# Two-stream transformer layers, a mixed recurrent block and a routed mixture of experts

A Trainium2 kernel in Tile, and a series of changes to it. Each change is traced through the code, then its result is given.

The activations stay in `res`, feature-major: 128 features on the partitions, eight chunks `k`, and 256 tokens along the free dimension. Two layers and a third block run first, after which a router ranks tokens per expert and `gather` builds each expert group's 128 input columns chunk by chunk on PE, with ACT and DVE applying scale and shift. The loop over eight groups `q` streams weights through the `raw` tiles, reads the chunks `XG`, and adds the weighted expert outputs back into `res` through `scatter_matrix`. While group `q` is multiplied, `ahead` makes the chunks of group `q + 1`; those of group 0 lie in the two halves of `acc2`, later ones in the nine places of `ring`. Tile derives the semaphore waits that the data needs and the slot releases from the recorded reads and writes, and the last pass transposes `res` to tokens, which are normalised and stored after the loop.

## The inputs

The reference program's inputs, by name, type and shape:

~~~text
x: float32 [1, 256, 1024]
c: float32 [1, 1024]
ctx: float32 [1, 256, 1024]
c_ctx: float32 [1024]
w_ada: float32 [2, 1024, 6144]
b_ada: float32 [2, 6144]
g_mix: float32 [2, 1024]
g_ffn: float32 [2, 1024]
w_in: float32 [2, 1024, 1280]
q_gain: float32 [2, 64]
k_gain: float32 [2, 64]
w_pool: float32 [2, 4, 64, 64]
pool_scale: float32 [2, 256]
w_four: float32 [2, 4, 64, 64]
w_out: float32 [2, 1024, 1024]
w_gate_up: float32 [2, 1024, 5632]
w_down: float32 [2, 2816, 1024]
c_2: float32 [1, 1024]
positions_2: int32 [1, 256]
w_ada_2: float32 [1, 1024, 6144]
b_ada_2: float32 [1, 6144]
norm1_g_2: float32 [1, 1024]
w_in_2: float32 [1, 1024, 3592]
b_gate_2: float32 [1, 8]
conv_w_2: float32 [1, 4, 1024]
conv_b_2: float32 [1, 1024]
attn_out_g_2: float32 [1, 512]
mlstm_out_g_2: float32 [1, 512]
w_out_2: float32 [1, 1024, 1024]
norm2_g_2: float32 [1, 1024]
w_rg_2: float32 [1, 1024, 4]
b_rg_2: float32 [1, 4]
w_re_2: float32 [1, 1024, 32]
b_re_2: float32 [1, 32]
w1_2: float32 [1, 32, 1024, 512]
w3_2: float32 [1, 32, 1024, 512]
w2_2: float32 [1, 32, 512, 1024]
norm_f_g_2: float32 [1024]
~~~

## The kernel

This version passes the check below. Parts that the changes do not touch are left out, as marked.

~~~python
import math
from contextlib import ExitStack
from itertools import chain
import concourse.bass as bass
import concourse.tile as tile
from concourse import mybir
from concourse.bass import ds
from concourse._compat import with_exitstack
F32 = mybir.dt.float32
F32R = mybir.dt.float32r
I32 = mybir.dt.int32
AF = mybir.ActivationFunctionType
OP = mybir.AluOpType
AX = mybir.AxisListType
PSUM = bass.MemoryType.PSUM
D = 1024
KD = 8
FF = 22
FBLK = ((0, 8), (8, 7), (15, 7))
EPS = 1e-6
DEPTH = 2
CAP = 32
FILL = ((1, 1, 1, 1, 1, 1, 1), (0, 0, 0, 1, 0, 1, 1))
LATE = (2, 2)
EARLY, LAST, HP2, RING = 6, 7, 8, 9
SIDE = ((12, 1.7), (3, 0.6))
RATIO = (2.5, 4)
TWO_PI = (6.28125, 0.0019350051879882812, 3.019916050561733e-07)
INV_2PI = 0.15915494309189535
HALF_PI = 1.5707963267948966
PI_IN = 3.1415925
MAGIC = 12582912.0
COLS = {}
_n = 0
for _name, _w in (
# ... lines 36 to 40 left out
    + [(f"pool_scale{l}", 2) for l in range(DEPTH)]
    + [("b_ada2", 48), ("norm1_g", 8), ("norm2_g", 8), ("norm_f_g", 8), ("conv_w", 32), ("conv_b", 8),
       ("attn_g", 4), ("mlstm_g", 4), ("b_gate", 1), ("invf", 1), ("sign", 1)]
):
    COLS[_name] = (_n, _w)
    _n += _w
NCOLS = _n
@with_exitstack
def network(ctx: ExitStack, tc: tile.TileContext, a, out, dbg=None):
    nc = tc.nc
    PE, ACT, DVE, POOL = nc.tensor, nc.scalar, nc.vector, nc.gpsimd
    cst = ctx.enter_context(tc.tile_pool(name="cst", bufs=1))
    rawp = ctx.enter_context(tc.tile_pool(name="rawp", bufs=6))
    psum = ctx.enter_context(tc.tile_pool(name="psum", bufs=1, space=PSUM))
    def load(name, shape, dtype=F32):
        t = cst.tile(shape, dtype, name=name + "_sb", tag=name)
        nc.sync.dma_start(t, a[name])
        return t
    silu_c = load("cvec", [128, 2, KD, 32])
    cols = load("cols", [128, NCOLS])
    ident = load("ident", [128, 128])
    headsel = load("headsel", [128, 2])
    res = cst.tile([128, KD, 256], F32, name="res")
    def r_(k, s):
        return (res if s == 0 else resc)[:, k]
    onescol = cst.tile([128, 1], F32, name="onescol")
    POOL.memset(onescol, 1.0)
    mhalf = cst.tile([128, 16], F32, name="mhalf")
    POOL.memset(mhalf, -0.5)
    def col(name, i=0, n=None):
        o, w = COLS[name]
        return cols[:, o + i:o + i + (n or 1)]
    def colv(name):
        o, w = COLS[name]
        return cols[:, o:o + w]
    raws, turn = [(rawp, "raw")] * 6, [0]
    def more_raw(name, n):
        p = ctx.enter_context(tc.tile_pool(name=name, bufs=n, reuse_waits="tile"))
        t = turn[0] % len(raws)
        raws[:] = raws[t:] + raws[:t] + [(p, "raw")] * n
        turn[0] = 0
    def raw_load(src, n):
        pool, tag = raws[turn[0] % len(raws)]
        turn[0] += 1
        t = pool.tile([128, 2048], F32, name="raw", tag=tag)
        nc.sync.dma_start(t[:, :n], src)
        return t
    def psmm():
        return psum.tile([128, 512], F32, name="mm", tag="mm", bufs=3)
    def pstp():
        return psum.tile([128, 512], F32, name="tp", tag="tp", bufs=2)
    ACT.activation(silu_c, silu_c, AF.Silu)
    mod = [cst.tile([128, 48, 2], F32, name=f"mod{i}") for i in range(3)]
    POOL.memset(mod[2], 0.0)
    def ada(i, j, pool):
        finish(ada_steps(i, j, pool))
    def ada_steps(i, j, pool):
        ps = psum.tile([128, 512], F32, name="ada", tag="ada")
# ... lines 99 to 105 left out
        r = pool.tile([128, 512], F32, name="adar", tag="adar", bufs=1)
# ... lines 107 to 114 left out
    def ada_dve_steps(i, j, pool):
        nv = 2 if i < 2 else 1
        accs = [pool.tile([128, 512], F32, name=f"dv{c}", tag=f"dv{c}", bufs=1) for c in range(nv)]
# ... lines 118 to 134 left out
    def scale_half(t, i, sec, gname, h):
        s = slice(4 * h, 4 * h + 4)
        DVE.scalar_tensor_tensor(t[:, s], mod[i][:, 8 * sec + 4 * h:8 * sec + 4 * h + 4, :], 1.0,
                                 colv(gname)[:, s, None].to_broadcast([128, 4, 2]), op0=OP.add, op1=OP.mult)
    def scale_cols(i, sec, gname):
        t = cst.tile([128, KD, 2], F32, name="A", bufs=2)
        for h in range(2):
            scale_half(t, i, sec, gname, h)
        return t
    def split(p, raw, n):
        wh = p.wp.tile([128, 1024], F32R, name="wh", tag="wh")
        wl = p.wp.tile([128, 1024], F32R, name="wl", tag="wl")
        ACT.activation(wh[:, :n], raw, AF.Copy)
        p.count += 1
        eng = POOL if p.share and p.count % p.share == 0 else DVE
        eng.tensor_tensor(out=wl[:, :n], in0=raw, in1=wh[:, :n], op=OP.subtract)
        return wh, wl
# ... lines 152 to 163 left out
    def finish(steps):
        while True:
            try:
                next(steps)
            except StopIteration as e:
                return e.value
    def linear(*a, **k):
        return finish(linear_steps(*a, **k))
    def rstd(p, acc, n):
        nt = n // 128
        pt = pstp()
        for c in range(nt):
            PE.matmul(pt[:, c:c + 1], acc[:, 128 * c:128 * c + 128], onescol, start=True, stop=True)
        ms = p.wk.tile([128, 4], F32, name="ms")
        DVE.tensor_scalar(ms[:, :nt], pt[:, :nt], 1.0 / D, EPS, op0=OP.mult, op1=OP.add)
        rs = p.wk.tile([128, 4], F32, name="rs")
        POOL.tensor_tensor(out=rs[:, :nt], in0=ms[:, :nt], in1=mhalf[:, :nt], op=OP.pow)
        return rs
    def rstd_bc(p, acc, n):
        rs = rstd(p, acc, n)
        return rows(rs, n // 128)
    def rows(rs, nt):
        bc = pstp()
        for c in range(nt):
            PE.transpose(bc[:, 128 * c:128 * c + 128], rs[:, c:c + 1].to_broadcast([128, 128]), ident)
        return bc
    def sq_acc(p, acc, k, parts):
        c = slice(256 * parts[0], 256 * parts[-1] + 256)
        sq = acc if k == 0 else p.wk.tile([128, p.n], F32, name="sq", tag="sq", bufs=p.sq)
        for s in parts:
            ACT.activation(sq[:, 256 * s:256 * s + 256], r_(k, s), AF.Square)
        if k:
            DVE.tensor_tensor(out=acc[:, c], in0=acc[:, c], in1=sq[:, c], op=OP.add)
    def new_acc(p):
        return p.wk.tile([128, p.n], F32, name="acc", tag="acc", bufs=1)
    def htiles(p):
        return (p.hp.tile([128, p.n], F32R, name="hh", tag="hh"), p.hp.tile([128, p.n], F32R, name="hl", tag="hl"))
    def modulated(p, acc, n, A, i, sec, mid=None):
        bc = rstd_bc(p, acc, n)
        hh, hl = [], []
        for k in range(KD):
            if k == 4 and mid:
                mid()
            t = p.wk.tile([128, p.n], F32, name="t", tag="t")
# ... lines 208 to 217 left out
    def split_act(p, src, n, scale=None, dst=None):
        h1, h2 = dst or htiles(p)
        if scale is None:
            ACT.activation(h1[:, :n], src, AF.Copy)
            DVE.tensor_tensor(out=h2[:, :n], in0=src, in1=h1[:, :n], op=OP.subtract)
        else:
            ACT.activation(h1[:, :n], src, AF.Copy, scale=scale)
            DVE.scalar_tensor_tensor(h2[:, :n], src, scale, h1[:, :n], op0=OP.mult, op1=OP.subtract)
        return h1, h2
    rope2 = cst.tile([128, 2, 256], F32, name="rope2")
    acc2 = rope2[:, 1]
    def rope_tables(wk):
        ang = wk.tile([128, 2, 256], F32, name="ang", tag="p")
        kf = wk.tile([128, 256], F32, name="kf", tag="p")
# ... lines 232 to 248 left out
    def fill(p, n):
        for _ in range(n):
            if todo:
                ada(*todo.pop(0), p.wk)
# ... lines 253 to 255 left out
    with ExitStack() as b1:
        hp = b1.enter_context(tc.tile_pool(name="hp", bufs=8))
        ap_ = b1.enter_context(tc.tile_pool(name="actp", bufs=20))
        wp = b1.enter_context(tc.tile_pool(name="wp", bufs=3))
        wk = b1.enter_context(tc.tile_pool(name="wk", bufs=2))
        c1 = b1.enter_context(tc.tile_pool(name="c1", bufs=1))
        resc = c1.tile([128, KD, 256], F32, name="resc")
        def load1(name, shape, src=None):
            t = c1.tile(shape, F32, name=name + "_sb", tag=name)
            nc.sync.dma_start(t, a[name] if src is None else src)
            return t
# ... lines 267 to 275 left out
        A1 = cst.tile([128, KD, 2], F32, name="A", bufs=2)
        scale_half(A1, 0, 1, "g_mix0", 0)
        first = []
        def second():
            first.append(raw_load(a["w_in"][0, 0], 2048))
            fill(P1, 2)
            scale_half(A1, 0, 1, "g_mix0", 1)
        hh, hl = modulated(P1, acc, 512, A1, 0, 0, second)
        for l in range(DEPTH):
# ... lines 285 to 293 left out
            def project(i):
                if i % 2 == 0:
                    held[0] = first.pop() if first else raw_load(a["w_in"][l, i // 2], 2048)
                o = 1024 * (i % 2)
                return linear_steps(P1, held[0][:, o:o + 1024], KD, hh, hl, 512 if i < 2 else n)
            def head_norm(ps, m, gain):
                t = ap_.tile([128, 512], F32, name="qt", tag="a")
                sq = wk.tile([128, 512], F32, name="sq")
# ... lines 302 to 307 left out
                st = wk.tile([128, 2, 8], F32, name="st")
# ... lines 309 to 311 left out
            def head_norm2(t, st, m, gain, key=False):
                mc = m // 128
                stw = wk.tile([128, 4, 128], F32, name="stw", tag="sq")
# ... lines 315 to 321 left out
                sw = wk.tile([128, 256], F32, name="sw")
# ... lines 323 to 327 left out
            def stacked(t, m, key):
                S = [ap_.tile([128, 512], F32R, name=f"S{b}", tag="a") for b in range(2)]
                low = ap_.tile([128, 512], F32R, name="low", tag="a") if key else None
# ... lines 331 to 340 left out
            if l == 0:
# ... lines 342 to 345 left out
                upad = c1.tile([128, 2, 2, 272], F32, name="upad")
                POOL.memset(upad, 0.0)
            ps = finish(project(1))
            vT = ap_.tile([128, 512], F32, name="vT", tag="a")
# ... lines 350 to 353 left out
            vtok = ap_.tile([128, 512], F32, name="vtok", tag="a")
# ... lines 355 to 360 left out
            def softmax(p, sc, nt, nk):
                mx = wk.tile([128, 4, 2], F32, name="mx", bufs=4)
# ... lines 363 to 374 left out
            def score(o, i, b, qc, kc):
                q, r = qT[i][0][b], slice(64 * b, 64 * b + 64)
                PE.matmul(o, q[:, qc], kS[b][:, kc], start=True, stop=False)
                PE.matmul(o, q[r, qc], klow[r, kc], start=False, stop=True)
            def scores():
                return psum.tile([128, 512], F32, name="sc", tag="sc", bufs=2)
            def attend(i, s, b, t):
                sc = psum.tile([128, 512], F32, name="sc", tag="sc", bufs=2)
# ... lines 383 to 388 left out
                p = wk.tile([128, 512], F32, name="p")
# ... lines 390 to 392 left out
            def weigh(p, i, s, b, t):
                pt = pstp()
                if s == 0:
                    if t == 0:
                        PT[b] = [ap_.tile([128, 2, 256], F32, name="pT", tag="a") for _ in range(2)]
# ... lines 398 to 402 left out
                else:
                    PT[b] = [ap_.tile([128, 2, 256], F32, name="pT", tag="a")]
# ... lines 405 to 419 left out
                if s == ns - 1:
                    dst = [ap_.tile([128, 512], F32R, name="ma", tag="a") for _ in range(2)]
# ... lines 422 to 435 left out
            def pooling(z):
                U = upad[:, z]
                d = wk.tile([128, 2, 256], F32, name="pd", tag="t")
                for s in range(ns):
                    w = wk.tile([128, 2, 272], F32, name="pw", bufs=1)
# ... lines 441 to 452 left out
            def fourier(z):
                ab = [ap_.tile([128, 2, 256], F32, name="ab", tag="a") for _ in range(ns)]
# ... lines 455 to 468 left out
                ft = wk.tile([128, 512], F32, name="t")
# ... lines 470 to 474 left out
            def other():
                def modulation(step):
                    for _ in range(FILL[l][step]):
                        yield from ada_steps(*todo.pop(0), P1.wk)
                        yield
# ... lines 480 to 497 left out
                for i in range(8, 10):
                    ps = yield from project(i)
                    uf[i - 8] = t = ap_.tile([128, 512], F32, name="uf", tag="a")
# ... lines 501 to 534 left out
            def tick():
                nonlocal credit
                credit += SIDE[l][1]
                while credit >= 1:
                    credit -= 1
                    next(side, None)
# ... lines 541 to 543 left out
            for bi, (f0, fn) in enumerate(FBLK):
                ah, al = [], []
                for f in range(f0, f0 + fn):
# ... lines 547 to 549 left out
                    sg = wk.tile([128, 512], F32, name="sg", tag="t")
# ... lines 551 to 553 left out
                    h1 = ap_.tile([128, 512], F32R, name="ah", tag="a")
                    h2 = ap_.tile([128, 512], F32R, name="al", tag="a")
                    ACT.activation(h1[:, :n], sg[:, :n], AF.Copy)
                    DVE.tensor_tensor(out=h2[:, :n], in0=sg[:, :n], in1=h1[:, :n], op=OP.subtract)
                    ah.append(h1)
                    al.append(h2)
                    tick()
                for u in range(4):
                    w = fn * 128
                    raw = raw_load(a[f"w_dn{bi}"][l, u], 2 * w)
                    for e in range(2):
# ... lines 565 to 567 left out
                        for s in range(ns):
                            c = slice(256 * s, 256 * s + 256)
                            DVE.scalar_tensor_tensor(r_(k, s), ps[:, c], mod[l][:, 40 + k, s:s + 1], r_(k, s),
                                                     op0=OP.mult, op1=OP.add)
                        if bi == len(FBLK) - 1 and l == 0:
                            sq_acc(P1, acc, k, (0, 1))
            list(side)
    A1 = scale_cols(2, 1, "norm1_g")
    more_raw("rawp2", EARLY)
    spare = [m.rearrange("p j c -> p (j c)") for m in mod[:2]]
    rs2 = spare[0][:, 64:66]
    big = ctx.enter_context(tc.tile_pool(name="big", bufs=1))
    def eight(i, name):
        return big.tile([128, 2048], F32, name=name, tag=f"big{i}")
    with ExitStack() as b2:
        P2 = Pools()
        P2.hp = b2.enter_context(tc.tile_pool(name="hp2", bufs=HP2))
        P2.wp = b2.enter_context(tc.tile_pool(name="wp2", bufs=3))
        P2.wk = wk = b2.enter_context(tc.tile_pool(name="wk2", bufs=2))
        P2.n, P2.share = 256, 3
        c2 = b2.enter_context(tc.tile_pool(name="c2", bufs=1))
        qk_m = eight(0, "qk_m").rearrange("p (c t) -> p c t", t=256)
        vn = eight(1, "vn")
        v_m = vn[:, 0:1024].rearrange("p (t c) -> p t c", t=2)
        nraw = vn[:, 1024:2048].rearrange("p (c t) -> p c t", t=256)
        qk_a = eight(2, "qk_a").rearrange("p (c t) -> p c t", t=256)
        va = eight(3, "va")
        v_a = va[:, 0:1024].rearrange("p (t c) -> p t c", t=2)
        araw = va[:, 1024:2048].rearrange("p (c t) -> p c t", t=256)
        def load2(name, shape, src=None):
            t = c2.tile(shape, F32, name=name + "_sb", tag=name)
            nc.sync.dma_start(t, a[name] if src is None else src)
            return t
        acc = new_acc(P2)
        for k in range(KD):
            sq_acc(P2, acc, k, (0,))
        cmask = load2("cmask", [128, 384])
        tmask = load2("tmask", [128, 128])
        wgate = qk_a[:, 0:2].rearrange("p a b -> p (a b)")
        nc.sync.dma_start(wgate, a["wgate"])
        ones4 = onescol[0:4].to_broadcast([4, 128])
        hh, hl = modulated(P2, acc, 256, A1, 2, 0)
        fill(P2, 2)
        gw = split(P2, wgate, 512)
        pg = psmm()
        for k in range(KD):
            s = slice(64 * k, 64 * k + 64)
            for i, (w, h) in enumerate(((0, hh), (0, hl), (1, hh))):
                PE.matmul(pg[0:64, 0:256], gw[w][:, s], h[k], start=k == 0 and i == 0, stop=k == KD - 1 and i == 2)
# ... lines 617 to 630 left out
        s8 = c2.tile([128, 4, 8], F32, name="s8")
# ... lines 632 to 640 left out
        mc = c2.tile([128, 5, 4], F32, name="mcols")
        DVE.tensor_copy(mc, pc[:, 0:20].rearrange("p (a b) -> p a b", b=4))
        def pair(u):
            raw = raw_load(a["w_in2"][u], 2048)
            for e in range(2):
                yield 2 * u + e, linear(P2, raw[:, 1024 * e:1024 * e + 1024], KD, hh, hl, 256)
# ... lines 647 to 664 left out
        def conv(u):
            for i, ps in pair(u):
                up = wk.tile([128, 260], F32, name="up", tag="sq")
# ... lines 668 to 670 left out
                t = wk.tile([128, 256], F32, name="cv", tag="t")
# ... lines 672 to 675 left out
        def roped(u):
            for i, ps in pair(u):
                t = qk_a[:, i - 8]
                ACT.activation(t, ps[:, 0:256], AF.Copy)
                sw = wk.tile([128, 256], F32, name="sw")
                DVE.stream_shuffle(sw, t, [(x + 16) % 32 for x in range(32)])
                DVE.tensor_tensor(out=sw, in0=sw, in1=rope2[:, 1], op=OP.mult)
                DVE.tensor_tensor(out=t, in0=t, in1=rope2[:, 0], op=OP.mult)
                DVE.tensor_tensor(out=t, in0=t, in1=sw, op=OP.add)
        def gates_o(u):
            for i, ps in pair(u):
                ACT.activation(o_m[:, i - 16], ps[:, 0:256], AF.Tanh, scale=0.5)
                DVE.tensor_scalar(o_m[:, i - 16], o_m[:, i - 16], 0.5, 0.5, op0=OP.mult, op1=OP.add)
        em = c2.tile([128, 2, 4], F32, name="em")
        sds = [None] * 4
        ACT.activation(em, mc[:, 3:5], AF.Exp, scale=-1.0)
        def mlstm_scores(h):
            pb = pstp()
            PE.matmul(pb[:, 0:256], ident[0:4, h:h + 1].to_broadcast([4, 128]), Mt, start=True, stop=True)
            dm = wk.tile([128, 384], F32, name="dm", tag="p")
# ... lines 696 to 699 left out
            ps = psum.tile([128, 512], F32, name="sc", tag="sc", bufs=2)
            PE.matmul(ps[:, 0:256], qk_m[:, 4 + h, c0], qk_m[:, h], start=True, stop=True)
            PE.matmul(ps[:, 256:384], qk_m[:, 4 + h, c1_], qk_m[:, h, c1_], start=True, stop=True)
            sds[h] = sd = wk.tile([128, 384], F32, name="sd", tag="p0")
            DVE.scalar_tensor_tensor(sd, ps[:, 0:384], 128.0 ** -0.5, dm, op0=OP.mult, op1=OP.mult)
        def mlstm_sums(h):
            sd = sds[h]
            pn = psum.tile([128, 512], F32, name="ada", tag="ada")
# ... lines 708 to 716 left out
            sq = wk.tile([128, 256], F32, name="sq2", tag="sq")
# ... lines 718 to 730 left out
        def mlstm_out(h):
            bc = pstp()
            for t in range(2):
                PE.transpose(bc[:, 128 * t:128 * t + 128], s8[:, h, 4 + t:5 + t].to_broadcast([128, 128]), ident)
            hm = nraw[:, h]
            DVE.scalar_tensor_tensor(hm, hm, col("mlstm_g", h), bc[:, 0:256], op0=OP.mult, op1=OP.mult)
            DVE.tensor_tensor(out=hm, in0=hm, in1=o_m[:, h], op=OP.mult)
            yh[4 + h], yl[4 + h] = split_act(P2, hm, 256)
        rsum = c2.tile([128, 4, 4], F32, name="rsum")
        s16 = c2.tile([128, 4, 4], F32, name="s16")
        pos = [None] * 4
        def att_scores(i):
            pos[i] = [None] * 2
            for b in range(2):
                r = slice(64 * b, 64 * b + 64)
                sc = psum.tile([128, 512], F32, name="sc", tag="sc", bufs=2)
                PE.matmul(sc[:, 0:128], qk_a[r, i, 0:128], qk_a[r, 4 + i, 0:128], start=True, stop=True)
                PE.matmul(sc[:, 128:384], qk_a[r, i, 128:256], qk_a[r, 4 + i, 0:256], start=True, stop=True)
                pos[i][b] = p = wk.tile([128, 384], F32, name="p", tag=f"p{b}")
                DVE.tensor_tensor(out=p, in0=sc[:, 0:384], in1=cmask, op=OP.add)
                mx = wk.tile([128, 2], F32, name="mx", bufs=4)
# ... lines 752 to 757 left out
        def att_sums(i):
            po = psum.tile([128, 512], F32, name="ada", tag="ada")
            PT = []
            for b in range(2):
# ... lines 762 to 765 left out
                pT = wk.tile([128, 384], F32, name="pT", tag="p")
# ... lines 767 to 775 left out
            sq = wk.tile([128, 256], F32, name="sq2", tag="sq")
# ... lines 777 to 787 left out
        def att_out(i):
            stw = wk.tile([128, 2, 128], F32, name="stw", tag="sq")
            DVE.tensor_copy(stw.rearrange("p a (b c) -> p a b c", b=2),
                            rsum[:, i].rearrange("p (a b) -> p a b", a=2)[:, :, :, None].to_broadcast([128, 2, 2, 64]))
            bc = pstp()
            for t in range(2):
                PE.transpose(bc[:, 128 * t:128 * t + 128], stw[:, t], ident)
            at = araw[:, i]
            DVE.scalar_tensor_tensor(at, at, col("attn_g", i), bc[:, 0:256], op0=OP.mult, op1=OP.mult)
            yh[i], yl[i] = split_act(P2, at, 256)
# ... lines 798 to 814 left out
        def route(k):
            pt = pstp()
            for c in range(2):
                PE.matmul(pl[0:36, 0:256], wrA[:, k + c], res[:, k + c], start=k + c == 0, stop=k + c == KD - 1)
                for t in range(2):
                    PE.transpose(pt[:, 256 * t + 128 * c:256 * t + 128 * c + 128],
                                 res[:, k + c, 128 * t:128 * t + 128], ident)
            ACT.activation(xtok[:, :, 128 * k:128 * k + 256], pt.rearrange("p (t d) -> p t d", t=2), AF.Copy)
# ... lines 823 to 865 left out
        A2 = scale_cols(2, 4, "norm2_g")
        rc = silu_c.rearrange("p a k c -> p (a k c)")
        ACT.dma_start(rc[:, 0:452], a["rconst"])
        wr, rbias, tri = rc[:, 0:288].rearrange("p (k n) -> p k n", k=KD), rc[:, 288:324], rc[:, 324:452]
        ones = onescol.to_broadcast([128, 128])
        wrA = wk.tile([128, KD, 36], F32, name="wrA", tag="p")
        rsum2 = wk.tile([128, 36], F32, name="rsum2", tag="t")
        DVE.tensor_tensor(out=wrA, in0=wr, in1=mod[2][:, 24:32, 0:1].to_broadcast([128, KD, 36]), op=OP.mult)
        DVE.reduce_sum(out=rsum2, in_=wrA.rearrange("p k n -> p n k"), axis=AX.X)
        pb = pstp()
        PE.matmul(pb[:, 0:36], ones, rsum2, start=True, stop=True)
        DVE.tensor_tensor(out=rbias, in0=rbias, in1=pb[:, 0:36], op=OP.add)
        DVE.tensor_tensor(out=wrA, in0=wr, in1=A2[:, :, 0:1].to_broadcast([128, KD, 36]), op=OP.mult)
        pl = psum.tile([128, 512], F32, name="sc", tag="sc", bufs=2)
        xtok = eight(0, "xtok").rearrange("p (t d) -> p t d", t=2)
        list(project_out(0))
        rs = rstd(P2, acc2, 256)
        DVE.tensor_copy(rs2, rs[:, 0:2])
        lt = wk.tile([36, 256], F32, name="lt", tag="sq")
        ACT.activation(lt, pl[0:36, 0:256], AF.Copy)
        lp = pstp()
        for t in range(2):
            PE.transpose(lp[:, 36 * t:36 * t + 36], lt[:, 128 * t:128 * t + 128], ident[0:36, 0:36])
        lg = rc[:, 0:72].rearrange("p (t n) -> p t n", t=2)
        for t in range(2):
            DVE.scalar_tensor_tensor(lg[:, t], lp[:, 36 * t:36 * t + 36], rs2[:, t:t + 1], rbias, op0=OP.mult, op1=OP.add)
    late = ctx.enter_context(tc.tile_pool(name="late", bufs=1))
    rk = spare[0][:, 0:64].rearrange("p (t e) -> p t e", t=2)
    wt = spare[1][:, 0:64].rearrange("p (t g e) -> p t g e", t=2, g=4)
    cnt = late.tile([128, 33], I32, name="cnt")
    ring = late.tile([128, RING, 128], F32, name="XG")
    iota = late.tile([128, 40], F32, name="iota")
    ACT.dma_start(iota, a["iota"])
    P3 = Pools()
    P3.wk = wk = ctx.enter_context(tc.tile_pool(name="wk3", bufs=2))
    P3.n = 256
    c3 = ctx.enter_context(tc.tile_pool(name="c3", bufs=1))
    more_raw("rawp3", LAST)
    raws[2 + EARLY:2 + EARLY] = [(big, "big1"), (big, "big2")]
    raws[6 + EARLY:6 + EARLY] = [(big, "big3")]
    if True:
        used = [72]
        def small(*shape):
            n = math.prod(shape)
            o, used[0] = used[0], used[0] + n
            names = "abc"[:len(shape)]
            return rc[:, o:o + n].rearrange(f"p ({' '.join(names)}) -> p {' '.join(names)}", **dict(zip(names, shape)))
        def first_max(x, n):
            m = small(2)
            DVE.reduce_max(out=m, in_=x, axis=AX.X)
            o = small(2, n)
            DVE.tensor_tensor(out=o, in0=x, in1=m[:, :, None].to_broadcast([128, 2, n]), op=OP.is_equal)
            DVE.tensor_tensor(out=o, in0=o, in1=iota[:, None, 32:32 + n].to_broadcast([128, 2, n]), op=OP.mult)
            km = small(2)
            DVE.reduce_max(out=km, in_=o, axis=AX.X)
            DVE.tensor_tensor(out=o, in0=o, in1=km[:, :, None].to_broadcast([128, 2, n]), op=OP.is_equal)
            return o, m
        gl = lg[:, :, 0:4]
        goh, gm = first_max(gl, 4)
        ge = small(2, 4)
        DVE.tensor_tensor(out=ge, in0=gl, in1=gm[:, :, None].to_broadcast([128, 2, 4]), op=OP.subtract)
        ACT.activation(ge, ge, AF.Exp)
        wg = small(2)
        DVE.reduce_sum(out=wg, in_=ge, axis=AX.X)
        DVE.reciprocal(wg, wg)
        E = small(2, 4, 8)
        DVE.tensor_tensor(out=E, in0=lg[:, :, 4:36].rearrange("p t (g e) -> p t g e", g=4),
                          in1=goh[:, :, :, None].to_broadcast([128, 2, 4, 8]), op=OP.mult)
        el = small(2, 8)
        DVE.reduce_sum(out=el, in_=E.rearrange("p t g e -> p t e g"), axis=AX.X)
        oh1, e1 = first_max(el, 8)
        DVE.scalar_tensor_tensor(el, oh1, -1e38, el, op0=OP.mult, op1=OP.add)
# ... lines 938 to 946 left out
        def outer(o, e):
            DVE.tensor_tensor(out=o, in0=goh[:, :, :, None].to_broadcast([128, 2, 4, 8]),
                              in1=e[:, :, None, :].to_broadcast([128, 2, 4, 8]), op=OP.mult)
# ... lines 950 to 953 left out
        DVE.tensor_tensor(out=tmp, in0=oh1, in1=oh2, op=OP.add)
        outer(wt, tmp)
        asg, wt = (x.rearrange("p t g e -> p t (g e)") for x in (asg, wt))
        pr = pstp()
        PE.matmul(pr[:, 0:32], tri, asg[:, 0], start=True, stop=True)
        PE.matmul(pr[:, 32:64], ones, asg[:, 0], start=True, stop=False)
        PE.matmul(pr[:, 32:64], tri, asg[:, 1], start=False, stop=True)
        DVE.scalar_tensor_tensor(rk, pr[:, 0:64].rearrange("p (a b) -> p a b", b=32), 1.0, asg,
                                 op0=OP.add, op1=OP.mult)
        def slots(t, e0, n, o):
            DVE.tensor_tensor(out=o.rearrange("p (e s) -> p e s", s=32),
                              in0=rk[:, t, e0:e0 + n, None].to_broadcast([128, n, 32]),
                              in1=iota[:, None, 0:32].to_broadcast([128, n, 32]), op=OP.is_equal)
        def gather(q):
            OH = c3.tile([128, 2, 128], F32, name="OH", bufs=2)
            for t in range(2):
                slots(t, 4 * q, 4, OH[:, t])
                DVE.tensor_scalar(OH[:, t], OH[:, t], rs2[:, t:t + 1], None, op0=OP.mult)
            for k in range(KD):
                ps = psum.tile([128, 512], F32, name="sc", tag="sc", bufs=2)
                for t in range(2):
                    PE.matmul(ps[:, 0:128], xtok[:, t, 128 * k:128 * k + 128], OH[:, t], start=t == 0, stop=t == 1)
                x = ring[:, (8 * q - 8 + k) % RING] if q else acc2[:, 128 * (k % 2):128 * (k % 2) + 128]
                scale, shift = A2[:, k, 0:1], mod[2][:, 24 + k, 0:1]
                if k % 2:
                    ACT.activation(x, ps[:, 0:128], AF.Identity, bias=shift, scale=scale)
                else:
                    DVE.tensor_scalar(x, ps[:, 0:128], scale, shift, op0=OP.mult, op1=OP.add)
                yield x
        def scatter_matrix(q):
            o = wk.tile([128, 2, 128], F32, name="ohw", tag="sq")
            for t in range(2):
                slots(t, 4 * q, 4, o[:, t])
                ot = o[:, t].rearrange("p (e s) -> p e s", s=32)
                DVE.tensor_tensor(out=ot, in0=ot, in1=wt[:, t, 4 * q:4 * q + 4, None].to_broadcast([128, 4, 32]),
                                  op=OP.mult)
            pt = pstp()
            for t in range(2):
                PE.transpose(pt[:, 128 * t:128 * t + 128], o[:, t], ident)
            WT = rope2[:, 0]
            DVE.tensor_copy(WT, pt[:, 0:256])
            return WT
        this = gather(0)
        XG = [next(this)]
        pr = pstp()
        for t in range(2):
            PE.matmul(pr[:, 0:32], ones, asg[:, t], start=t == 0, stop=t == 1)
        DVE.tensor_copy(cnt[:, 0:32], pr[:, 0:32])
        DVE.reduce_max(out=cnt[:, 32:33], in_=pr[:, 0:32], axis=AX.X)
    def overflow():
        with ExitStack() as bo:
            dr = bo.enter_context(tc.tile_pool(name="ovd", bufs=1, space=bass.MemoryType.DRAM))
            wrow = wk.tile([32, 256], F32, name="wrow", tag="sq")
            h2T = lambda k: xtok[:, :, 128 * k:128 * k + 128]
            bc = wk.tile([128, 256], F32, name="bc", tag="sq")
            ACT.activation(bc, rows(rs2, 2)[:, 0:256], AF.Copy)
            for k in range(0, KD, 2):
                pt = pstp()
                for c in range(4):
                    d = 128 * (k + c // 2)
                    PE.transpose(pt[:, 128 * c:128 * c + 128], xtok[:, c % 2, d:d + 128], ident)
                for c in range(2):
                    h, o = h2T(k + c), 256 * c
                    DVE.scalar_tensor_tensor(h, pt[:, o:o + 256].rearrange("p (t d) -> p t d", t=2),
                                             A2[:, k + c, 0:1], bc.rearrange("p (t d) -> p t d", t=2),
                                             op0=OP.mult, op1=OP.mult)
                    ACT.activation(h, h, AF.Identity, bias=mod[2][:, 24 + k + c, 0:1])
            DVE.scalar_tensor_tensor(wo, rk, float(CAP), wt, op0=OP.is_gt, op1=OP.mult)
            pt = pstp()
            for t in range(2):
                PE.transpose(pt[0:32, 128 * t:128 * t + 128], wo[:, t], ident)
            DVE.tensor_copy(wrow, pt[0:32, 0:256])
            wd = dr.tile([8, 4, 256], F32, name="wd")
            nc.sync.dma_start(wd.rearrange("q e t -> (q e) t"), wrow)
            w13 = eight(2, "w13").rearrange("p (k m c) -> p k m c", k=KD, m=2)
            wa = eight(3, "wa").rearrange("p (a f t) -> p a f t", a=2, f=4)
            w2, act = wa[:, 0], wa[:, 1]
            with tc.For_i(0, 8) as q:
                for e in range(4):
                    p, j = divmod(e, 2)
                    n = nc.values_load(cnt[0:1, ds(q * 4 + e, 1)], min_val=0, max_val=256)
                    with tc.If(n > CAP):
                        nc.sync.dma_start(wb, wd[ds(q, 1), e, :].to_broadcast([128, 256]))
                        for f in range(4):
                            ps = [psmm(), psmm()]
                            for m in range(2):
                                o = 1024 * j + 512 * m + 128 * f
                                src = a["w13"][ds(q, 1), :, p, :, o:o + 128]
                                nc.sync.dma_start(w13[:, :, m], src.rearrange("o k p f -> p (o k) f"))
                                for k in range(KD):
                                    PE.matmul(ps[m][:, 0:256], w13[:, k, m], h2T(k),
                                              start=k == 0, stop=k == KD - 1)
                            ACT.activation(act[:, f], ps[0][:, 0:256], AF.Silu)
                            DVE.tensor_tensor(out=act[:, f], in0=act[:, f], in1=ps[1][:, 0:256], op=OP.mult)
                            DVE.tensor_tensor(out=act[:, f], in0=act[:, f], in1=wb, op=OP.mult)
                        for k in range(KD):
                            o = 128 * (k % 2)
                            if k % 2 == 0:
                                m, s = k // 4, slice(128 * (k % 4), 128 * (k % 4) + 256)
                                for h in range(2):
                                    src = a["w2"][ds(q, 1), m, h, p, :, j, :, s]
                                    nc.sync.dma_start(w2[:, 2 * h:2 * h + 2], src.rearrange("o p f c -> p (o f) c"))
                            ps = psmm()
                            for f in range(4):
                                PE.matmul(ps[:, 0:256], w2[:, f, o:o + 128], act[:, f], start=f == 0, stop=f == 3)
                            DVE.scalar_tensor_tensor(res[:, k], ps[:, 0:256], mod[2][:, 40 + k, 0:1],
                                                     res[:, k], op0=OP.mult, op1=OP.add)
    if True:
        for q in range(8):
            ahead = gather(q + 1) if q < 7 else iter(())
            after = []
            pgu = [psmm(), psmm()]
            for k in range(KD):
                XG += [next(this)] if len(XG) <= k else []
                after += [x for x in (next(ahead, None),) if x is not None]
                for p in range(2):
                    raw = raw_load(a["w13"][q, k, p], 2048)
                    for m in range(2):
                        for j in range(2):
                            e = 2 * p + j
                            PE.matmul(pgu[m][32 * e:32 * e + 32, :], XG[k][:, 32 * e:32 * e + 32],
                                      raw[:, 1024 * j + 512 * m:1024 * j + 512 * m + 512],
                                      start=k == 0, stop=k == KD - 1)
            if q == 0:
                raws[:] = [r for r in raws if r[0] is not big]
                turn[0] -= 3
                ay = eight(1, "ay")
                aT, wo = ay[:, 0:512], ay[:, 1536:1600].rearrange("p (t e) -> p t e", t=2)
                wb = ay[:, 1600:1856]
            XG = after
            WT = scatter_matrix(q)
            g = silu_c.rearrange("p a k c -> p (a k c)")
            ACT.activation(g, pgu[0], AF.Silu)
            DVE.tensor_tensor(out=g, in0=g, in1=pgu[1], op=OP.mult)
            pt = pstp()
            for c in range(4):
                PE.transpose(pt[:, 128 * c:128 * c + 128], g[:, 128 * c:128 * c + 128], ident)
            DVE.tensor_copy(aT, pt)
            py = [psum.tile([128, 512], F32, name="sc", tag="sc", bufs=2) for _ in range(2)]
            if q == 7:
                gains, diag = (eight(2, "gains")[:, o:o + 1024] for o in (0, 1024))
                for k in range(KD):
                    DVE.tensor_scalar(diag[:, 128 * k:128 * k + 128], ident, col("norm_f_g", k), None, op0=OP.mult)
                for h in range(2):
                    pt = pstp()
                    PE.matmul(pt, ones, diag[:, 512 * h:512 * h + 512], start=True, stop=True)
                    ACT.activation(gains[:, 512 * h:512 * h + 512], pt, AF.Copy)
                ends = [[psmm(), psmm()], [psmm(), psum.tile([128, 512], F32, name="ada", tag="ada")]]
                squares = spare[1][:, 64:72].rearrange("p (t c) -> p t c", t=2)
                def finish_chunk(k):
                    for t in range(2):
                        e, c = ends[t][k // 4], 128 * (k % 4)
                        PE.transpose(e[:, c:c + 128], res[:, k, 128 * t:128 * t + 128], ident)
                        if k % 2:
                            sq = wk.tile([128, 256], F32, name="sq", tag="sq")
                            ACT.activation(sq, e[:, c - 128:c + 128], AF.Square,
                                           accum_out=squares[:, t, k // 2:k // 2 + 1])
            for m in range(2):
                for h in range(2):
                    for p in range(2):
                        raw = raw_load(a["w2"][q, m, h, p].rearrange("p j f c -> p (j f c)"), 2048)
                        for i in range(2):
                            f = 2 * h + i
                            for j in range(2):
                                e = 2 * p + j
                                PE.matmul(py[m][32 * e:32 * e + 32, :], aT[:, 128 * f + 32 * e:128 * f + 32 * e + 32],
                                          raw[:, 1024 * j + 512 * i:1024 * j + 512 * i + 512],
                                          start=f == 0, stop=f == 3)
                y = ay[:, 512 + 512 * m:1024 + 512 * m]
                ACT.activation(y, py[m], AF.Copy)
                for c in range(2):
                    po = pstp()
                    for e in range(2):
                        s = 256 * c + 128 * e
                        PE.matmul(po[:, 256 * e:256 * e + 256], y[:, s:s + 128], WT, start=True, stop=True)
                    for e in range(2):
                        k = 4 * m + 2 * c + e
                        DVE.scalar_tensor_tensor(res[:, k], po[:, 256 * e:256 * e + 256], mod[2][:, 40 + k, 0:1],
                                                 res[:, k], op0=OP.mult, op1=OP.add)
                        if q == 7:
                            finish_chunk(k)
            if q == 6:
                most = nc.values_load(cnt[0:1, 32:33], min_val=0, max_val=256)
                with tc.If(most > CAP):
                    overflow()
        ms, rs = spare[1][:, 72:74], spare[1][:, 74:76]
        DVE.reduce_sum(out=ms, in_=squares, axis=AX.X)
        DVE.tensor_scalar(ms, ms, 1.0 / D, EPS, op0=OP.mult, op1=OP.add)
        POOL.tensor_tensor(out=rs, in0=ms, in1=mhalf[:, 0:2], op=OP.pow)
        o = eight(0, "o").rearrange("p (t d) -> p t d", t=2)
        for h in range(2):
            for t in range(2):
                d = slice(512 * h, 512 * h + 512)
                DVE.scalar_tensor_tensor(o[:, t, d], ends[t][h], rs[:, t:t + 1], gains[:, d], op0=OP.mult, op1=OP.mult)
                nc.sync.dma_start(out[t, :, d], o[:, t, d])
def layout(inp):
    import numpy as np
    f = lambda n: np.asarray(inp[n])
    A = {}
    chunks = lambda v: v.reshape(-1, 128).T
    A["xT"] = f("x")[0].T.reshape(KD, 128, 256).transpose(1, 0, 2)
    A["ctxT"] = f("ctx")[0].T.reshape(KD, 128, 256).transpose(1, 0, 2)
    cv = np.zeros((128, 2, KD, 32), np.float32)
    cv[:, 0, :, 0] = chunks(f("c")[0])
    cv[:, 0, :, 1] = chunks(f("c_ctx"))
    cv[:, 1, :, 0] = chunks(f("c_2")[0])
    A["cvec"] = cv
    ada = np.concatenate([f("w_ada"), f("w_ada_2")])
    A["w_ada"] = ada.reshape(3, 2, 4, 128, 12, 512).transpose(0, 4, 1, 3, 2, 5).reshape(3, 12, 2, 128, 2048)
    def ntiles(w, per=2):
        k, n = w.shape
        w = w.reshape(k // 128, 128, n // (128 * per), per, 128)
        return w.transpose(2, 1, 3, 0, 4).reshape(n // (128 * per), 128, -1)
    qperm = np.concatenate([np.r_[64 * i:64 * i + 64, 64 * (i + 4):64 * (i + 4) + 64] for i in range(4)])
    inperm = np.r_[512:768, qperm, 768:1280]
    A["w_in"] = np.stack([ntiles(w[:, inperm]) for w in f("w_in")])
    outperm = np.r_[qperm, 512:1024]
    A["w_out"] = np.stack([ntiles(w[outperm]) for w in f("w_out")])
    gu = f("w_gate_up").reshape(DEPTH, D, 2, FF, 128).transpose(0, 1, 3, 2, 4).reshape(DEPTH, D, -1)
    A["w_gu"] = np.stack([ntiles(w) for w in gu])
    for b, (f0, fn) in enumerate(FBLK):
        A[f"w_dn{b}"] = np.stack([ntiles(w[128 * f0:128 * (f0 + fn)]) for w in f("w_down")])
    cols = np.zeros((128, NCOLS), np.float32)
    def put(name, v):
        o, w = COLS[name]
        cols[:, o:o + w] = v
    for l in range(DEPTH):
# ... lines 1181 to 1183 left out
        put(f"q_gain{l}", np.tile(f("q_gain")[l], 2)[:, None])
        put(f"k_gain{l}", np.tile(f("k_gain")[l], 2)[:, None])
# ... lines 1186 to 1223 left out
    def blockdiag(w):
        o = np.zeros((DEPTH, 128, 2, 128), np.float32)
        for g in range(4):
            r = 64 * (g % 2)
            o[:, r:r + 64, g // 2, r:r + 64] = w[:, g]
        return o
    A["wpool"] = blockdiag(f("w_pool"))
    A["wfour"] = blockdiag(f("w_four"))
    A["ident"] = np.eye(128, dtype=np.float32)
    p = np.arange(128)
    A["headsel"] = (np.stack([p < 64, p >= 64], 1) / 64).astype(np.float32)
# ... lines 1235 to 1244 left out
    for g in range(2):
        s = slice(64 * g, 64 * g + 64)
        dc[s, 64 * g:64 * g + 64] = np.cos(th)
        dc[s, 128 + 64 * g:128 + 64 * g + 64] = np.sin(th)
    A["dftc"] = dc.astype(np.float32)
    th = 2 * np.pi * ((t[:, None] * t[None]) % 256) / 256
    dt = np.stack([np.cos(th), -np.sin(th)]) / 128
    A["dftt"] = dt.reshape(2, 2, 128, 256).transpose(2, 0, 1, 3).reshape(128, 4, 256).astype(np.float32)
    ic = np.zeros((128, 2, 256))
    for g, w in enumerate((2, 4, 8, 16)):
# ... lines 1255 to 1257 left out
    q = np.arange(128)
    late = np.where(q[None] > q[:, None], -1e30, 0.0)
    A["cmask"] = np.concatenate([late, np.zeros((128, 128)), late], 1).astype(np.float32)
    A["tmask"] = (-late.T).astype(np.float32)
    A["iota"] = np.broadcast_to(np.r_[1:33, 8:0:-1], (128, 40)).astype(np.float32)
    return {k: np.ascontiguousarray(v) for k, v in A.items()}
def kernel(**inputs):
    import numpy as np
# ... lines 1266 to 1268 left out
    nc = bacc.Bacc("TRN2", target_bir_lowering=False, num_devices=1)
    args = {k[:-3]: nc.dram_tensor(k, v.shape, mybir.dt.from_np(v.dtype), kind="ExternalInput").ap()
            for k, v in arrays.items()}
    out = nc.dram_tensor("out", (2, 128, D), F32, kind="ExternalOutput").ap()
    with tile.TileContext(nc) as tc:
        network(tc, args, out)
    r = run_bass_kernel_spmd(nc, [arrays], core_ids=[0])
    return np.ascontiguousarray(r.results[0]["out"].reshape(1, 256, D))
~~~

## The check

Each version is built for the chip and then run in the instruction-level simulator with its race detector on. The run must end, and the outputs must be finite and agree with the reference within bounds. A version can fail by a data race (a PSUM bank conflict among them), a semaphore race, a deadlock, NaN or inf, wrong values, a read of memory that it has not written, or a refusal by the build. The simulator fills memory that was never written with NaN and refuses most reads of bytes that still belong to an earlier tile. Tile gives a tile its slot at its first write; tiles of one tag take their slots in the order in which the code first writes them, while other ready work may be reordered; a deadlock over slots is found when the kernel is built.

## Change 1, to the kernel above

~~~diff
--- before.py
+++ after.py
@@ -1090,24 +1090,6 @@
                 PE.transpose(pt[:, 128 * c:128 * c + 128], g[:, 128 * c:128 * c + 128], ident)
             DVE.tensor_copy(aT, pt)
             py = [psum.tile([128, 512], F32, name="sc", tag="sc", bufs=2) for _ in range(2)]
-            if q == 7:
-                gains, diag = (eight(2, "gains")[:, o:o + 1024] for o in (0, 1024))
-                for k in range(KD):
-                    DVE.tensor_scalar(diag[:, 128 * k:128 * k + 128], ident, col("norm_f_g", k), None, op0=OP.mult)
-                for h in range(2):
-                    pt = pstp()
-                    PE.matmul(pt, ones, diag[:, 512 * h:512 * h + 512], start=True, stop=True)
-                    ACT.activation(gains[:, 512 * h:512 * h + 512], pt, AF.Copy)
-                ends = [[psmm(), psmm()], [psmm(), psum.tile([128, 512], F32, name="ada", tag="ada")]]
-                squares = spare[1][:, 64:72].rearrange("p (t c) -> p t c", t=2)
-                def finish_chunk(k):
-                    for t in range(2):
-                        e, c = ends[t][k // 4], 128 * (k % 4)
-                        PE.transpose(e[:, c:c + 128], res[:, k, 128 * t:128 * t + 128], ident)
-                        if k % 2:
-                            sq = wk.tile([128, 256], F32, name="sq", tag="sq")
-                            ACT.activation(sq, e[:, c - 128:c + 128], AF.Square,
-                                           accum_out=squares[:, t, k // 2:k // 2 + 1])
             for m in range(2):
                 for h in range(2):
                     for p in range(2):
@@ -1120,7 +1102,10 @@
                                           raw[:, 1024 * j + 512 * i:1024 * j + 512 * i + 512],
                                           start=f == 0, stop=f == 3)
                 y = ay[:, 512 + 512 * m:1024 + 512 * m]
-                ACT.activation(y, py[m], AF.Copy)
+                if m:
+                    DVE.tensor_copy(y, py[m])
+                else:
+                    ACT.activation(y, py[m], AF.Copy)
                 for c in range(2):
                     po = pstp()
                     for e in range(2):
@@ -1131,21 +1116,16 @@
                         DVE.scalar_tensor_tensor(res[:, k], po[:, 256 * e:256 * e + 256], mod[2][:, 40 + k, 0:1],
                                                  res[:, k], op0=OP.mult, op1=OP.add)
                         if q == 7:
-                            finish_chunk(k)
+                            sq_acc(P3, acc2, k, (0,))
             if q == 6:
                 most = nc.values_load(cnt[0:1, 32:33], min_val=0, max_val=256)
                 with tc.If(most > CAP):
                     overflow()
-        ms, rs = spare[1][:, 72:74], spare[1][:, 74:76]
-        DVE.reduce_sum(out=ms, in_=squares, axis=AX.X)
-        DVE.tensor_scalar(ms, ms, 1.0 / D, EPS, op0=OP.mult, op1=OP.add)
-        POOL.tensor_tensor(out=rs, in0=ms, in1=mhalf[:, 0:2], op=OP.pow)
-        o = eight(0, "o").rearrange("p (t d) -> p t d", t=2)
-        for h in range(2):
-            for t in range(2):
-                d = slice(512 * h, 512 * h + 512)
-                DVE.scalar_tensor_tensor(o[:, t, d], ends[t][h], rs[:, t:t + 1], gains[:, d], op0=OP.mult, op1=OP.mult)
-                nc.sync.dma_start(out[t, :, d], o[:, t, d])
+        bc = rstd_bc(P3, acc2, 256)
+        for k in range(KD):
+            DVE.scalar_tensor_tensor(res[:, k], res[:, k], col("norm_f_g", k), bc[:, 0:256], op0=OP.mult, op1=OP.mult)
+            if k % 2:
+                nc.sync.dma_start(out[:, k - 1:k + 1], res[:, k - 1:k + 1])
 def layout(inp):
     import numpy as np
     f = lambda n: np.asarray(inp[n])
@@ -1269,7 +1249,7 @@
     nc = bacc.Bacc("TRN2", target_bir_lowering=False, num_devices=1)
     args = {k[:-3]: nc.dram_tensor(k, v.shape, mybir.dt.from_np(v.dtype), kind="ExternalInput").ap()
             for k, v in arrays.items()}
-    out = nc.dram_tensor("out", (2, 128, D), F32, kind="ExternalOutput").ap()
+    out = nc.dram_tensor("out", (128, KD, 256), F32, kind="ExternalOutput").ap()
     with tile.TileContext(nc) as tc:
         network(tc, args, out)
     r = run_bass_kernel_spmd(nc, [arrays], core_ids=[0])
~~~

The change computes the final norm feature-major, with `sq_acc` into `acc2`, `rstd_bc` and scaling of `res` in place, copies `py[1]` on DVE, and declares `out` as `(128, KD, 256)`. Two things are to be checked: whether `acc2` has no remaining reader of its earlier contents when `sq_acc` first writes it, and whether the returned `reshape(1, 256, D)` reads `out` in the order in which it was stored.

`gather(0)` writes its chunks alternately to the two 128-column halves of `acc2`, and their readers are the `PE.matmul(pgu[m]...` lines of pass `q` = 0. Later groups use `ring`. `sq_acc(P3, acc2, k, (0,))` first runs at `q` = 7 with `k` = 0, where `sq = acc` lets the ACT Square overwrite all 256 columns. Those matmuls are recorded readers of `acc2`, so the Square is ordered after them, seven passes later. Nothing still wants the old contents.

`res[:, k]` has features on its partitions and tokens on its columns. `nc.sync.dma_start(out[:, k - 1:k + 1], res[:, k - 1:k + 1])` therefore puts feature 128k + p of token t at `out[p, k, t]`, flat offset 2048p + 256k + t.

The host keeps `reshape(1, 256, D)`, which moves nothing and reads token i, feature d at offset 1024i + d. Offset 1 is p = 0, k = 0, t = 1: feature 0 of token 1, returned as feature 1 of token 0. Row 0 becomes four features of all 256 tokens, so finite values are returned at the wrong elements.

Verdict: it gives wrong values.

Result: the version gave wrong values.

~~~text
output 0 (1, 256, 1024): relative error 1.415e+00 (under 2e-2 is asked for); farthest at (0, 111, 67): -53.43339157104492 for 34.826229095458984
~~~

## Change 2, to the kernel above

~~~diff
--- before.py
+++ after.py
@@ -890,10 +890,10 @@
         for t in range(2):
             DVE.scalar_tensor_tensor(lg[:, t], lp[:, 36 * t:36 * t + 36], rs2[:, t:t + 1], rbias, op0=OP.mult, op1=OP.add)
     late = ctx.enter_context(tc.tile_pool(name="late", bufs=1))
-    rk = spare[0][:, 0:64].rearrange("p (t e) -> p t e", t=2)
-    wt = spare[1][:, 0:64].rearrange("p (t g e) -> p t g e", t=2, g=4)
+    rk = mod[0].rearrange("p j c -> p (j c)")[:, 0:64].rearrange("p (t e) -> p t e", t=2)
+    wt = mod[1].rearrange("p j c -> p (j c)")[:, 0:64].rearrange("p (t g e) -> p t g e", t=2, g=4)
     cnt = late.tile([128, 33], I32, name="cnt")
-    ring = late.tile([128, RING, 128], F32, name="XG")
+    ring, place = late.tile([128, RING, 128], F32, name="XG"), [0]
     iota = late.tile([128, 40], F32, name="iota")
     ACT.dma_start(iota, a["iota"])
     P3 = Pools()
@@ -973,7 +973,8 @@
                 ps = psum.tile([128, 512], F32, name="sc", tag="sc", bufs=2)
                 for t in range(2):
                     PE.matmul(ps[:, 0:128], xtok[:, t, 128 * k:128 * k + 128], OH[:, t], start=t == 0, stop=t == 1)
-                x = ring[:, (8 * q - 8 + k) % RING] if q else acc2[:, 128 * (k % 2):128 * (k % 2) + 128]
+                x = ring[:, place[0] % RING]
+                place[0] += 1
                 scale, shift = A2[:, k, 0:1], mod[2][:, 24 + k, 0:1]
                 if k % 2:
                     ACT.activation(x, ps[:, 0:128], AF.Identity, bias=shift, scale=scale)
@@ -1090,24 +1091,6 @@
                 PE.transpose(pt[:, 128 * c:128 * c + 128], g[:, 128 * c:128 * c + 128], ident)
             DVE.tensor_copy(aT, pt)
             py = [psum.tile([128, 512], F32, name="sc", tag="sc", bufs=2) for _ in range(2)]
-            if q == 7:
-                gains, diag = (eight(2, "gains")[:, o:o + 1024] for o in (0, 1024))
-                for k in range(KD):
-                    DVE.tensor_scalar(diag[:, 128 * k:128 * k + 128], ident, col("norm_f_g", k), None, op0=OP.mult)
-                for h in range(2):
-                    pt = pstp()
-                    PE.matmul(pt, ones, diag[:, 512 * h:512 * h + 512], start=True, stop=True)
-                    ACT.activation(gains[:, 512 * h:512 * h + 512], pt, AF.Copy)
-                ends = [[psmm(), psmm()], [psmm(), psum.tile([128, 512], F32, name="ada", tag="ada")]]
-                squares = spare[1][:, 64:72].rearrange("p (t c) -> p t c", t=2)
-                def finish_chunk(k):
-                    for t in range(2):
-                        e, c = ends[t][k // 4], 128 * (k % 4)
-                        PE.transpose(e[:, c:c + 128], res[:, k, 128 * t:128 * t + 128], ident)
-                        if k % 2:
-                            sq = wk.tile([128, 256], F32, name="sq", tag="sq")
-                            ACT.activation(sq, e[:, c - 128:c + 128], AF.Square,
-                                           accum_out=squares[:, t, k // 2:k // 2 + 1])
             for m in range(2):
                 for h in range(2):
                     for p in range(2):
@@ -1120,7 +1103,10 @@
                                           raw[:, 1024 * j + 512 * i:1024 * j + 512 * i + 512],
                                           start=f == 0, stop=f == 3)
                 y = ay[:, 512 + 512 * m:1024 + 512 * m]
-                ACT.activation(y, py[m], AF.Copy)
+                if m:
+                    DVE.tensor_copy(y, py[m])
+                else:
+                    ACT.activation(y, py[m], AF.Copy)
                 for c in range(2):
                     po = pstp()
                     for e in range(2):
@@ -1131,21 +1117,16 @@
                         DVE.scalar_tensor_tensor(res[:, k], po[:, 256 * e:256 * e + 256], mod[2][:, 40 + k, 0:1],
                                                  res[:, k], op0=OP.mult, op1=OP.add)
                         if q == 7:
-                            finish_chunk(k)
+                            sq_acc(P3, acc2, k, (0,))
             if q == 6:
                 most = nc.values_load(cnt[0:1, 32:33], min_val=0, max_val=256)
                 with tc.If(most > CAP):
                     overflow()
-        ms, rs = spare[1][:, 72:74], spare[1][:, 74:76]
-        DVE.reduce_sum(out=ms, in_=squares, axis=AX.X)
-        DVE.tensor_scalar(ms, ms, 1.0 / D, EPS, op0=OP.mult, op1=OP.add)
-        POOL.tensor_tensor(out=rs, in0=ms, in1=mhalf[:, 0:2], op=OP.pow)
-        o = eight(0, "o").rearrange("p (t d) -> p t d", t=2)
-        for h in range(2):
-            for t in range(2):
-                d = slice(512 * h, 512 * h + 512)
-                DVE.scalar_tensor_tensor(o[:, t, d], ends[t][h], rs[:, t:t + 1], gains[:, d], op0=OP.mult, op1=OP.mult)
-                nc.sync.dma_start(out[t, :, d], o[:, t, d])
+        bc = rstd_bc(P3, acc2, 256)
+        for k in range(KD):
+            DVE.scalar_tensor_tensor(res[:, k], res[:, k], col("norm_f_g", k), bc[:, 0:256], op0=OP.mult, op1=OP.mult)
+            if k % 2:
+                nc.sync.dma_start(out[:, k - 1:k + 1], res[:, k - 1:k + 1])
 def layout(inp):
     import numpy as np
     f = lambda n: np.asarray(inp[n])
@@ -1269,8 +1250,8 @@
     nc = bacc.Bacc("TRN2", target_bir_lowering=False, num_devices=1)
     args = {k[:-3]: nc.dram_tensor(k, v.shape, mybir.dt.from_np(v.dtype), kind="ExternalInput").ap()
             for k, v in arrays.items()}
-    out = nc.dram_tensor("out", (2, 128, D), F32, kind="ExternalOutput").ap()
+    out = nc.dram_tensor("out", (128, KD, 256), F32, kind="ExternalOutput").ap()
     with tile.TileContext(nc) as tc:
         network(tc, args, out)
     r = run_bass_kernel_spmd(nc, [arrays], core_ids=[0])
-    return np.ascontiguousarray(r.results[0]["out"].reshape(1, 256, D))
+    return np.ascontiguousarray(r.results[0]["out"].transpose(2, 1, 0).reshape(1, 256, D))
~~~

The change places every `gather` chunk in `ring` by a running counter `place`, computes the final norm feature-major through `acc2`, and transposes the new `out` layout on the host. Two things are to be checked: whether each chunk in `ring` has had its last read when `place[0] % RING` returns to its slot, and whether the host's `transpose(2, 1, 0)` matches the layout stored in `out`.

`XG = [next(this)]` takes count 0 before the loop. In pass `q` = 0 each step `k` then draws a chunk of `this` (from `k` = 1 on) and a chunk of `ahead`. So chunk k of `gather(0)` has count 2k and chunk k of `gather(1)` has count 2k + 1. The latter go into `after` and are read only in pass `q` = 1.

`RING` is 9. Count 1, chunk 0 of `gather(1)`, lies in place 1. Count 10, chunk 5 of `gather(0)`, has 10 % 9 = 1 and overwrites it. Counts 12 and 14 overwrite places 3 and 5, which hold chunks 1 and 2 of `gather(1)`. `ring` is one tile, so no slot wait protects them. Pass `q` = 1 multiplies chunks 5, 6 and 7 of group 0 as its own chunks 0, 1 and 2, and its experts add wrong outputs to `res`.

The stores put feature 128k + p of token t at `out[p, k, t]`. `transpose(2, 1, 0)` gives `[t, k, p]`, and the reshape makes column 128k + p, so the layout agrees. The values in it are wrong.

Verdict: it gives wrong values.

Result: the version gave wrong values.

~~~text
output 0 (1, 256, 1024): relative error 2.726e-01 (under 2e-2 is asked for); farthest at (0, 112, 351): -20.956119537353516 for 42.80849075317383
~~~

## Change 3, to the kernel above

~~~diff
--- before.py
+++ after.py
@@ -1136,16 +1136,11 @@
                 most = nc.values_load(cnt[0:1, 32:33], min_val=0, max_val=256)
                 with tc.If(most > CAP):
                     overflow()
-        ms, rs = spare[1][:, 72:74], spare[1][:, 74:76]
-        DVE.reduce_sum(out=ms, in_=squares, axis=AX.X)
-        DVE.tensor_scalar(ms, ms, 1.0 / D, EPS, op0=OP.mult, op1=OP.add)
-        POOL.tensor_tensor(out=rs, in0=ms, in1=mhalf[:, 0:2], op=OP.pow)
-        o = eight(0, "o").rearrange("p (t d) -> p t d", t=2)
-        for h in range(2):
-            for t in range(2):
-                d = slice(512 * h, 512 * h + 512)
-                DVE.scalar_tensor_tensor(o[:, t, d], ends[t][h], rs[:, t:t + 1], gains[:, d], op0=OP.mult, op1=OP.mult)
-                nc.sync.dma_start(out[t, :, d], o[:, t, d])
+        bc = rstd_bc(P3, acc2, 256)
+        for k in range(KD):
+            DVE.scalar_tensor_tensor(res[:, k], res[:, k], col("norm_f_g", k), bc[:, 0:256], op0=OP.mult, op1=OP.mult)
+            if k % 2:
+                nc.sync.dma_start(out[:, k - 1:k + 1], res[:, k - 1:k + 1])
 def layout(inp):
     import numpy as np
     f = lambda n: np.asarray(inp[n])
@@ -1269,7 +1264,7 @@
     nc = bacc.Bacc("TRN2", target_bir_lowering=False, num_devices=1)
     args = {k[:-3]: nc.dram_tensor(k, v.shape, mybir.dt.from_np(v.dtype), kind="ExternalInput").ap()
             for k, v in arrays.items()}
-    out = nc.dram_tensor("out", (2, 128, D), F32, kind="ExternalOutput").ap()
+    out = nc.dram_tensor("out", (128, KD, 256), F32, kind="ExternalOutput").ap()
     with tile.TileContext(nc) as tc:
         network(tc, args, out)
     r = run_bass_kernel_spmd(nc, [arrays], core_ids=[0])
~~~

The change replaces the token-major ending with `rstd_bc` on `acc2`, in-place scaling of `res` and stores to an `out` of shape `(128, KD, 256)`, keeping `finish_chunk`. Two things are to be checked: whether the returned `reshape(1, 256, D)` reads `out` in the order in which it was stored, and whether `acc2` holds the summed squares of the final `res` when `rstd_bc` reads it.

`nc.sync.dma_start(out[:, k - 1:k + 1], res[:, k - 1:k + 1])` stores feature 128k + p of token t at flat offset 2048p + 256k + t. The host's `reshape(1, 256, D)` reads token i, feature d at 1024i + d, so offset 1, feature 0 of token 1, would come back as feature 1 of token 0. That is a fault, but it acts on the host, after the kernel has ended.

`acc2` is last written by `gather(0)`: chunk 6 by DVE into columns 0:128, chunk 7 by ACT into 128:256. Pass `q` = 7 still calls `finish_chunk(k)`, whose sums go to `squares`; no `sq_acc` touches `acc2` there.

`rstd` therefore sums signed modulated activations over 128 partitions, not squares. `ms` is that sum times 1/1024 plus 1e-6, so every column whose sum lies below -0.001024 gets a negative `ms`. Signed sums over 256 columns include such ones. `POOL.tensor_tensor(... op=OP.pow)` raises them to -0.5, which is NaN, and `PE.transpose` in `rows` spreads each over all partitions of `bc`, a `tp` tile. This happens before any store.

Verdict: it produces NaN or inf.

Result: the version produced NaN or inf.

~~~text
NonfiniteError: tp_12853 has 5760 nan elements, 17.578125%
~~~

## Change 4, to the kernel above

~~~diff
--- before.py
+++ after.py
@@ -1090,24 +1090,6 @@
                 PE.transpose(pt[:, 128 * c:128 * c + 128], g[:, 128 * c:128 * c + 128], ident)
             DVE.tensor_copy(aT, pt)
             py = [psum.tile([128, 512], F32, name="sc", tag="sc", bufs=2) for _ in range(2)]
-            if q == 7:
-                gains, diag = (eight(2, "gains")[:, o:o + 1024] for o in (0, 1024))
-                for k in range(KD):
-                    DVE.tensor_scalar(diag[:, 128 * k:128 * k + 128], ident, col("norm_f_g", k), None, op0=OP.mult)
-                for h in range(2):
-                    pt = pstp()
-                    PE.matmul(pt, ones, diag[:, 512 * h:512 * h + 512], start=True, stop=True)
-                    ACT.activation(gains[:, 512 * h:512 * h + 512], pt, AF.Copy)
-                ends = [[psmm(), psmm()], [psmm(), psum.tile([128, 512], F32, name="ada", tag="ada")]]
-                squares = spare[1][:, 64:72].rearrange("p (t c) -> p t c", t=2)
-                def finish_chunk(k):
-                    for t in range(2):
-                        e, c = ends[t][k // 4], 128 * (k % 4)
-                        PE.transpose(e[:, c:c + 128], res[:, k, 128 * t:128 * t + 128], ident)
-                        if k % 2:
-                            sq = wk.tile([128, 256], F32, name="sq", tag="sq")
-                            ACT.activation(sq, e[:, c - 128:c + 128], AF.Square,
-                                           accum_out=squares[:, t, k // 2:k // 2 + 1])
             for m in range(2):
                 for h in range(2):
                     for p in range(2):
@@ -1120,7 +1102,10 @@
                                           raw[:, 1024 * j + 512 * i:1024 * j + 512 * i + 512],
                                           start=f == 0, stop=f == 3)
                 y = ay[:, 512 + 512 * m:1024 + 512 * m]
-                ACT.activation(y, py[m], AF.Copy)
+                if m:
+                    DVE.tensor_copy(y, py[m])
+                else:
+                    ACT.activation(y, py[m], AF.Copy)
                 for c in range(2):
                     po = pstp()
                     for e in range(2):
@@ -1131,21 +1116,16 @@
                         DVE.scalar_tensor_tensor(res[:, k], po[:, 256 * e:256 * e + 256], mod[2][:, 40 + k, 0:1],
                                                  res[:, k], op0=OP.mult, op1=OP.add)
                         if q == 7:
-                            finish_chunk(k)
+                            sq_acc(P3, acc2, k, (0,))
             if q == 6:
                 most = nc.values_load(cnt[0:1, 32:33], min_val=0, max_val=256)
                 with tc.If(most > CAP):
                     overflow()
-        ms, rs = spare[1][:, 72:74], spare[1][:, 74:76]
-        DVE.reduce_sum(out=ms, in_=squares, axis=AX.X)
-        DVE.tensor_scalar(ms, ms, 1.0 / D, EPS, op0=OP.mult, op1=OP.add)
-        POOL.tensor_tensor(out=rs, in0=ms, in1=mhalf[:, 0:2], op=OP.pow)
-        o = eight(0, "o").rearrange("p (t d) -> p t d", t=2)
-        for h in range(2):
-            for t in range(2):
-                d = slice(512 * h, 512 * h + 512)
-                DVE.scalar_tensor_tensor(o[:, t, d], ends[t][h], rs[:, t:t + 1], gains[:, d], op0=OP.mult, op1=OP.mult)
-                nc.sync.dma_start(out[t, :, d], o[:, t, d])
+        bc = rstd_bc(P3, acc2, 256)
+        for k in range(KD):
+            DVE.scalar_tensor_tensor(res[:, k], res[:, k], col("norm_f_g", k), bc[:, 0:256], op0=OP.mult, op1=OP.mult)
+            if k % 2:
+                nc.sync.dma_start(out[:, k - 1:k + 1], res[:, k - 1:k + 1])
 def layout(inp):
     import numpy as np
     f = lambda n: np.asarray(inp[n])
@@ -1269,8 +1249,8 @@
     nc = bacc.Bacc("TRN2", target_bir_lowering=False, num_devices=1)
     args = {k[:-3]: nc.dram_tensor(k, v.shape, mybir.dt.from_np(v.dtype), kind="ExternalInput").ap()
             for k, v in arrays.items()}
-    out = nc.dram_tensor("out", (2, 128, D), F32, kind="ExternalOutput").ap()
+    out = nc.dram_tensor("out", (128, KD, 256), F32, kind="ExternalOutput").ap()
     with tile.TileContext(nc) as tc:
         network(tc, args, out)
     r = run_bass_kernel_spmd(nc, [arrays], core_ids=[0])
-    return np.ascontiguousarray(r.results[0]["out"].reshape(1, 256, D))
+    return np.ascontiguousarray(r.results[0]["out"].transpose(2, 1, 0).reshape(1, 256, D))
~~~

The change computes the final norm feature-major through `sq_acc`, `acc2` and `rstd_bc`, copies `py[1]` on DVE, and stores `res` to a `(128, KD, 256)` `out` that the host transposes. Two things are to be checked: whether `acc2` holds only the squares of the final `res` when `rstd_bc` reads it, and whether `transpose(2, 1, 0)` matches the layout stored in `out`.

`sq_acc(P3, acc2, k, (0,))` is called at `q` = 7 with k = 4m + 2c + e, in the order 0 to 7. At k = 0, `sq = acc` makes the ACT Square write all 256 columns of `acc2`, replacing the chunks of `gather(0)`, whose matmuls were in pass 0. For k = 1 to 7 the square goes to a `wk3` tile and DVE adds it.

Each call follows the `DVE.scalar_tensor_tensor(res[:, k], ...` that makes the last update of that chunk; `overflow()` stands in pass 6. `WT` is `rope2[:, 0]`, the other half of the tile, so it leaves `acc2` alone. `rstd_bc` reads eight squares per column, and the scaling in place waits for `bc`, hence for every Square.

The four stores, at k = 1, 3, 5 and 7, cover chunks 0 to 7 after both chunks of each pair are scaled. They put feature 128k + p of token t at `out[p, k, t]`. `transpose(2, 1, 0)` yields `[t, k, p]`, and `reshape(1, 256, D)` places it at row t, column 128k + p. Every output element has its own position.

Verdict: it passes the check.

Result: the version passed the check.
